# A change to a kernel

A Trainium2 kernel in raw Bass. Each change is traced through the code before it is run; then its result is given, and at the end why.

## The inputs

From the reference program:

~~~python
D_MODEL = 1024
BATCH = 1
SEQ = 512
DEPTH = 1
D_PLE = 256
HEAD_DIM = 64
ROPE_DIM = HEAD_DIM // 4
ROPE_THETA = 500000.0
N_HEADS_A = 8
N_HEADS_B = 8
WIDTH_A = N_HEADS_A * HEAD_DIM
WIDTH_B = N_HEADS_B * HEAD_DIM
N_IDX_HEADS = 8
IDX_DIM = 64
TOPK_MAX = 256
Q_BLOCK = 128
EPS = 1e-6
NEG = -1e30
SPLITS = (WIDTH_A, HEAD_DIM, HEAD_DIM, WIDTH_A,
          N_IDX_HEADS * IDX_DIM, IDX_DIM, N_IDX_HEADS,
          WIDTH_B, WIDTH_B, WIDTH_B, N_HEADS_B, WIDTH_B)
D_IN = sum(SPLITS)
DEPTH_2 = 2
GRID_W = 64
CTX_LEN = 256
D_MIX = D_MODEL
BRANCH_W = D_MIX // 2
A_HEADS = 8
A_QK = BRANCH_W // (2 * A_HEADS)
A_V = 2 * A_QK
CONV_W = 3
C_HEADS = 8
C_HEAD_DIM = BRANCH_W // C_HEADS
NA_KH = 8
NA_KW = 16
D_GROUPS = 8
D_GROUP_W = BRANCH_W // D_GROUPS
ROPE_BASE = 10000.0
N_EVEN = (DEPTH_2 + 1) // 2
N_ODD = DEPTH_2 // 2
EVEN_IN = 8 * BRANCH_W
ODD_IN = 6 * BRANCH_W
_drawn_inputs = setup_inputs
def setup_inputs(seed=0):
    out = dict(first_inputs(seed))
    for name, value in second_inputs(seed + 1).items():
        if name != "x":
            out[name + "_2"] = value
    return out
def setup_inputs(seed=0):
    import zlib
    import numpy as np
    out = dict(_drawn_inputs(seed))
    spreads = {}
    factors = {'g_post': 13.034,
     'g_ple': 17.108,
     'lam_a_2': 64.0,
     'subln_a_2': 34.301,
     'rpb_c_2': 38.17,
     'b_mod_2': 7.485,
     'norm_pre_2': 2.787,
     'norm_post_2': 3.896}
    for name, (base, spread) in spreads.items():
        noise = np.random.default_rng([zlib.crc32(name.encode()), seed]).standard_normal(out[name].shape)
        drawn = base * np.exp(spread * noise) if base else spread * noise
        out[name] = __import__('jax').numpy.asarray(drawn.astype(out[name].dtype))
    for name, factor in factors.items():
        out[name] = (out[name] * factor).astype(out[name].dtype)
    return out
~~~

## The kernel

This version passes the check below. Parts that the changes do not touch are left out, as marked.

~~~python
from contextlib import ExitStack
import numpy as np
import concourse.bass as bass
from concourse import mybir
F32 = mybir.dt.float32
F32R = mybir.dt.float32r
ALU = mybir.AluOpType
ACT = mybir.ActivationFunctionType
AX = mybir.AxisListType
P = 128
S = 512
L = 256
# ... lines 13 to 16 left out
HEADS = 8
# ... lines 18 to 46 left out
COL = {}
_c = 0
for _name, _w in (("g_pre", 8), ("npre0", 8), ("npre1", 8), ("bmod0", 24), ("bmod1", 24), ("c", 8),
                  ("c_ctx", 8), ("conv", 12), ("subln", 1), ("b_forget", 1), ("mask2", 2),
                  ("mask4", 4), ("eps", 1)):
# ... lines 52 to 90 left out
def lay_out(a):
# ... lines 92 to 99 left out
    halves = lambda name, m: {f"{name}{j}": m[:, 512 * j:512 * j + 512] for j in range(m.shape[1] // 512)}
    wm = a["w_merge"][0]
    chunks |= halves("ma", wm[:, :D]) | halves("mb", wm[:, D:])
    chunks |= halves("ba", a["w_branch_a"][0]) | halves("bb", a["w_branch_b"][0])
    second_bb = a["w_in_even_2"][0][:, 2048:2560]
    chunks |= halves("wo", a["w_out"][0]) | halves("ple", a["w_ple"][0]) | halves("pg", a["w_ple_gate"][0])
    for l in range(2):
        chunks |= halves(f"mod{l}_", a["w_mod_2"][l])
    we = a["w_in_even_2"][0]
    for j, n in enumerate(("e_q", "e_k", "e_v", "e_ga", "bb", "cb", "ub", "gc")):
# ... lines 110 to 113 left out
    chunks |= halves("eo", a["w_out_2"][0]) | halves("oo", a["w_out_2"][1]) | halves("dft", dft)
    stream = np.zeros((N_UNITS, P, 512), f)
    for name, units in UNITS.items():
        m = chunks[name]
        stream[units, :, :m.shape[1]] = m.reshape(len(units), P, m.shape[1])
# ... lines 119 to 121 left out
    def put(name, v):
        v = np.asarray(v)
        cols[:v.shape[0], COL[name][0]:COL[name][1]] = v
# ... lines 125 to 136 left out
    put("mask2", (i[:, None] // 64 == np.arange(2)[None, :]).astype(f))
    put("mask4", (i[:, None] // 32 == np.arange(4)[None, :]).astype(f))
# ... lines 139 to 143 left out
    bias = np.full((HEADS, 2, 64, 14, 64), NEG, f)
# ... lines 145 to 148 left out
    out = {
        "stream": stream, "cols": cols, "bias": bias.reshape(HEADS, P, 14 * 64),
# ... lines 151 to 157 left out
    return {n: np.ascontiguousarray(v) for n, v in out.items()}
class Attention:
    def __init__(self, tiles, keys, maps, wide):
        self.tiles, self.keys, self.maps, self.wide = tiles, keys, maps, wide
        self.duos = [(pair, t) for pair in range(HEADS // 2) for t in range(tiles)]
        self.steps = 2 * len(self.duos)
# ... lines 164 to 172 stand in the diff
            return ctx.enter_context(nc.sbuf_tensor(name, shape, dt))
        def sem(name):
            return ctx.enter_context(nc.semaphore(name))
        XH, XL = (sb(n, [P, NK, S], F32R) for n in ("x_high", "x_low"))
        CH, CL = (sb(n, [P, NK, L], F32R) for n in ("ctx_high", "ctx_low"))
        BH, BL = (sb(n, [P, 4, S], F32R) for n in ("b_high", "b_low"))
        KH, KL = (sb(n, [P, 4, S + L], F32R) for n in ("k_high", "k_low"))
        QM = sb("q_masked", [P, 4, 2, S], F32R)
        CT = sb("decay", [HEADS, 2, S], F32R)
# ... lines 182 to 187 left out
        COLS = sb("cols_sb", [P, N_COLS])
# ... lines 189 to 196 left out
        def arena(at, *shape):
            n = int(np.prod(shape))
            assert at + n <= AR_COLS, (at, shape)
            v = AR[:, at:at + n]
            if len(shape) == 2:
                v = v.rearrange("p (a b) -> p a b", a=shape[0])
            if len(shape) == 3:
                v = v.rearrange("p (a b c) -> p a b c", a=shape[0], b=shape[1])
# ... lines 205 to 208 left out
        col = lambda name, k=0: COLS[:, COL[name][0] + k:COL[name][0] + k + 1]
# ... lines 210 to 215 left out
        def sig(name):
            if name not in named:
                named[name] = sem(name)
            return named[name]
        def tile_in(t):
            return sig(f"x_in{t}" if t < ST else f"ctx_in{t - ST}")
        before, begun = {}, {}
# ... lines 223 to 230 left out
        def filled(eng, key):
            b, n = fills[key]
            eng.wait_ge(bank_full[b], n + 1)
            return BANK[b]
        def consumed(eng, key):
            b, n = fills[key]
            eng.wait_ge(bank_free[b], n + 1)
# ... lines 238 to 245 left out
        featc = [("fc", j, L * j, L * j + L) for j in range(2)]
# ... lines 247 to 249 left out
        for n, spec in (("qi qa qb kb ga gb ma0 ma1 mb0 mb1 ba0 ba1 bb0 bb1 n_q gn gd", feat),
                        ("vb wo0 wo1 ple0 ple1 pg0 pg1 ud dft0 dft1 oo0 oo1", tok),
                        ("e_q e_k e_ga cb ub bb gc n_k", feat + featc), ("e_v n_v eo0 eo1", tok + tokc),
                        (" ".join(f"mod{l}_{i}" for l in range(2) for i in range(6)), [("m", 0, 0, 512)])):
            SPEC |= {chunk: spec for chunk in n.split()}
        ATT = {
            "a": Attention(tiles=ST, keys=lambda t: P * (t + 1), maps=1, wide=512),
            "b": Attention(tiles=ST, keys=lambda t: P * (t + 1), maps=1, wide=512),
            "d": Attention(tiles=ST, keys=lambda t: S + L, maps=2, wide=S + L),
            "dc": Attention(tiles=LT, keys=lambda t: L, maps=2, wide=L),
            "n": Attention(tiles=ST, keys=lambda t: S + L, maps=1, wide=S + L),
# ... lines 261 to 273 stand in the diff
            return 2 * m if a.wide > 512 else 2 * (i % 2) + m
        A_X = arena(0, ST, D)
        A_JUNK = arena(4096, D)
        A_MASK = arena(0, 1280)
        A_QA = arena(1280, 4, S)
        A_QB = arena(3328, 4, S)
# ... lines 280 to 282 left out
        A_QI = arena(7744, 4, S)
        A_SCW = arena(7744, 3, S)
        A_SC = arena(9792, 3, S)
# ... lines 286 to 291 left out
        ROPE_A = ([(A_KF[:, i, :], ("keys", i)) for i in range(2)]
                  + [(q[:, j, :], (c, j)) for c, q in (("qi", A_QI), ("qa", A_QA)) for j in range(4)])
        def pt_at(name, d, hh, c0, w):
            places = A_PT if name in "ab" else N_PT if name == "n" else E_PT
            return places[:, 2 * (d % 2) + hh, c0:c0 + w]
# ... lines 297 to 304 left out
        M_JUNK = QM[:, 0, :, :].rearrange("p a n -> p (a n)")
# ... lines 306 to 309 left out
        rows_of = lambda tiles: [tiles[:, t, :] for t in range(tiles.shape[1])]
        G_T = arena(8192, 4, S)
        E_QT = arena(0, 4, S)
        E_QC = arena(2048, 4, L)
# ... lines 314 to 317 left out
        E_P = arena(6144, 4, S + L)
        E_PT = arena(9216, 4, S + L)
# ... lines 320 to 322 left out
        E_Z, E_ZC = arena(3072, 4, S), arena(5120, 4, L)
        E_Y, E_YC = arena(6144, 4, S), arena(8192, 4, L)
        E_ZCP, E_YCP = arena(5120, 2, S), arena(8192, 2, S)
        pair = lambda t: t.rearrange("p (a n) -> p a n", a=2)
# ... lines 327 to 330 left out
        ROPE_E = [(E_QT[:, j, :], ("e_q", j)) for j in range(4)] + [(E_KF[:, j, :], ("e_k", j)) for j in range(4)]
        N_QT = arena(0, 4, S)
        N_V = arena(2048, ST + LT, 512)
        N_B = arena(5120, 2, 14 * 64)
        N_P = arena(6912, 3, S + L)
        N_PT = arena(9216, 4, S + L)
# ... lines 337 to 346 left out
        qm_last = {}
        IDENT_R, CAUSAL_R = MASKR[:, 0, :], MASKR[:, 1, :]
        @block.tensor
        def _(pe):
# ... lines 351 to 371 left out
            X, C, B, CA, MXS = (by_k(*p) for p in ((XH, XL, NK), (CH, CL, NK), (BH, BL, 4), (CHA, CLA, 4), (MX, MX, NK)))
# ... lines 373 to 375 left out
            def unit(chunk, k, x, c=None):
# ... lines 377 to 381 left out
                for i, (kind, j, a, b) in enumerate(spec):
# ... lines 383 to 385 left out
                    if kind == "fc":
                        first, second = slice(a, a + P), slice(a + P, b)
                        for n, (w, r) in enumerate(((wh, hi), (wh, lo), (wl, hi))):
                            pe.matmul(acc[:, 0:L], w[:, first], r, start=(k == 0 and n == 0), stop=False)
                        passes = ((wh[:, second], hi), (wh[:, second], lo), (wl[:, second], hi))
                        o = acc[:, L:2 * L]
# ... lines 392 to 423 left out
            def gemm(chunk, x, c=None, ready=None):
                n = len(UNITS[chunk])
                for k in range(n):
                    if ready:
                        ready(k)
# ... lines 429 to 435 left out
            def turns(name, tiles, src, n_k):
                for k in range(n_k):
                    acc = next_bank((name, k))
                    for t in range(tiles):
                        mm = pe.transpose(acc[:, P * t:P * t + P], src[t][:, P * k:P * k + P], ident)
                    fills_bank(mm, (name, k))
            def turn_pairs(name, src):
                for p in range(NK // 2):
                    acc = next_bank((name, p))
                    for k in range(2):
                        for t in range(LT):
                            c = L * k + P * t
                            mm = pe.transpose(acc[:, c:c + P], src[:, t, P * (2 * p + k):P * (2 * p + k) + P], ident)
                    fills_bank(mm, (name, p))
            def rotate(name, tiles, perm):
                for i, (q, src) in enumerate(tiles):
# ... lines 452 to 460 stand in the diff
                    part = slice(c0, min(c0 + 512, n_keys))
                    passes = [(qh, kh[:, part], c0), (ql, kh[:, part], c0), (qh, kl[:, part], c0), *extra]
                    for n, (l, r, c) in enumerate(passes):
                        mm = pe.matmul(acc[:, c:c + r.shape[-1]], l, r, start=n == 0, stop=n == len(passes) - 1)
                fills_bank(mm, key)
                qm_last[prep] = key
            def attention(name, keys_of, v_of, p_of, pt_of, extra=lambda head, t, w: ()):
                a = ATT[name]
                lead = 1 if a.maps * a.wide > 1024 else 2
# ... lines 470 to 476 stand in the diff
                        return
                    n = a.keys(a.tile(i)) // P
                    pe.wait_ge(sig(f"{name}_p"), i + 1)
# ... lines 480 to 486 left out
                def values(i):
                    d, half = divmod(i - 3, 2)
                    if d < 0:
                        return
                    pr, t = a.duos[d]
                    n, key = a.keys(t) // P, (name, "O", d)
                    middle = (n + 1) // 2
                    if half == 0:
                        for hh in range(2):
                            for c in range(0, n, 4):
                                consumed(pe, (name, "T", 2 * d + hh, c))
                        open_bank(key, 6 + d % 2)
                    acc = BANK[fills[key][0]]
                    for kt in range(*((0, middle) if half == 0 else (middle, n))):
                        for hh in range(2):
                            mm = pe.matmul(acc[64 * hh:64 * hh + 64, 0:P], v_of(2 * pr + hh, kt),
                                           pt_of(d, hh, kt), start=kt == 0, stop=kt == n - 1)
                    if n == 1:
                        if half == 0:
                            fills_bank(mm, key)
                    elif half == 1:
                        fills_bank(mm, key)
                for i in range(lead):
                    for m in range(a.maps):
                        score(i, m)
                for i in range(a.steps):
                    if a.maps == 1:
# ... lines 514 to 521 left out
                turn(a.steps - 1)
                for i in range(a.steps, a.steps + 3):
# ... lines 524 to 527 left out
            gemm("keys", X, ready=turned("xT"))
            gemm("qi", X)
            gemm("qa", X)
            rotate("rope_a", ROPE_A, "perm_a")
            pe.wait_ge(sig("ki_split"), 1)
            for h in range(HEADS):
# ... lines 534 to 540 stand in the diff
                        unit("qb", i // 3, X)
            gemm("kb", X)
            gemm("vb", X)
            pv_a = (lambda head, kt: A_VW[:, kt, 0:64], lambda i: A_P[:, i % 4, :],
                    lambda d, hh, kt: A_PT[:, 2 * (d % 2) + hh, P * kt:P * kt + P])
            attention("a", lambda pr, w: (BH[:, 0, 0:w], BL[:, 0, 0:w]), *pv_a)
# ... lines 547 to 552 left out
            def decay(head, t, w):
                one = MASKR[0:HEADS, 0, head:head + 1].broadcast_to((HEADS, P))
                return ((one, CT[:, 0, 0:w], 0), (one, CT[:, 1, 0:w], 0), (IDENT_R, CAUSAL_R, P * t))
            attention("b", lambda pr, w: (KH[:, pr, 0:w], KL[:, pr, 0:w]),
                      lambda head, kt: A_VB[:, kt, 64 * head:64 * head + 64], *pv_a[1:], extra=decay)
# ... lines 558 to 562 left out
            gemm("ba0", CA, ready=split("oa_lo"))
# ... lines 564 to 566 left out
            gemm("bb0", B, ready=split("ob_lo"))
            gemm("bb1", B)
            gemm("wo0", X, ready=split("mrg_lo"))
# ... lines 570 to 572 left out
            gemm("ple0", B, ready=turned("pT"))
# ... lines 574 to 576 left out
            gemm("pg0", X, ready=turned("x1T"))
# ... lines 578 to 592 left out
            gemm("e_q", X, C, ready=split("x2T_lo"))
# ... lines 594 to 601 left out
            pv = (lambda head, kt: E_V[:, kt, 64 * head:64 * head + 64], lambda i: E_P[:, 2 * (i % 2), :],
                  lambda d, hh, kt: E_PT[:, 2 * (d % 2) + hh, P * kt:P * kt + P])
            keys = lambda pr, w: (KH[:, pr, 0:w], KL[:, pr, 0:w])
            attention("d", keys, *pv)
            attention("dc", keys, *pv)
# ... lines 607 to 614 left out
            mixed = [(BH[:, k, :], BL[:, k, :]) for k in range(4)] + X[4:]
            mixed_c = [(KH[:, k, 0:L], KL[:, k, 0:L]) for k in range(4)] + C[4:]
            gemm("eo0", mixed, mixed_c, ready=lambda k: pe.wait_ge(sig("mix_lo"), 3 * (k // 2) + 3))
# ... lines 618 to 620 left out
            gemm("n_q", X, ready=split("x3T_lo"))
# ... lines 622 to 630 left out
            attention("n", keys, lambda head, kt: N_V[:, kt, 64 * head:64 * head + 64],
                      lambda i: N_P[:, i % 3, :], lambda d, hh, kt: N_PT[:, 2 * (d % 2) + hh, P * kt:P * kt + P])
            for chunk in ("gn", "ud", "gd"):
                gemm(chunk, X)
            gemm("dft0", B, ready=turned("ud"))
# ... lines 636 to 645 left out
            gemm("oo0", mixed, ready=split("nix_lo"))
            gemm("oo1", mixed)
        QUERIES = {"a": A_QA, "b": A_QB, "n": N_QT}
        @block.gpsimd
        def _(pool):
            def low_weights(first, last):
                for u in range(first, last + 1):
# ... lines 653 to 656 left out
                    pool.tensor_tensor(WL[:, u % ROOM, :], RAW[:, g % 2, u % 4, :],
                                       WH[:, u % ROOM, :].bitcast(F32), ALU.subtract).then_inc(w_lo, 1)
            def low_queries(name):
                for head in range(HEADS):
# ... lines 661 to 671 stand in the diff
                last = UNITS[chunk][-1] + ROOM - 1
                low_weights(at, last)
                at = last + 1
                for name in names.split():
                    low_queries(name)
            low_weights(at, N_UNITS - 1)
        @block.sync
        def _(sp):
# ... lines 680 to 685 left out
            sp.dma_start(LAM[:, :], dram["lam"].broadcast_to((P, P))).then_inc(sig("consts_in"), 16)
# ... lines 687 to 695 left out
        def _(act):
            at = [0]
            def high(upto):
                while at[0] <= min(upto, N_UNITS - 1):
                    u = at[0]
# ... lines 701 to 705 left out
                    at[0] += 1
            def ahead(chunk):
                high(UNITS[chunk][-1] + ROOM - 1)
# ... lines 709 to 713 left out
            def rms(name, n, src, ready, junk, c=SSQ, width=D, each=False):
                squares_summed, b = stage("squares_summed", name, n)
                for t in range(n):
                    ready(t)
# ... lines 718 to 720 left out
                    if each:
                        root_made, r = stage("root_made", name, n)
                        act.wait_ge(squares_summed, b + t + 1)
                        act.activation(scr(c + t), scr(c + t), ACT.Sqrt, bias=col("eps"), scale=1.0 / width)\
# ... lines 725 to 729 left out
                act.activation(scr(c, n), scr(c, n), ACT.Sqrt, bias=col("eps"), scale=1.0 / width)\
                   .then_inc(root_made, 1)
            def guest_rows(host):
# ... lines 733 to 737 left out
                else:
                    row = MROW[:, i % 2, :]
                    turned = [m for m in MODS if m not in ((0, 4), (0, 5))]
                    n = turned.index((layer, i))
# ... lines 742 to 752 stand in the diff
                    act.wait_ge(sig("consts_in"), 16 * 5)
            rms("x", ST, lambda t: A_X[:, t, :], x_ready, A_JUNK)
            for n in range(2):
                act.copy(MASKR[:, n, :], SQC[:, n, :]).then_inc(sig("mask_r"), 1)
            high(2)
            for k in range(NK):
                ps = filled(act, ("xT", k))
                act.activation(XH[:, k, :], ps[:, :], ACT.Copy, scale=col("g_pre", k)).then_inc(sig("xT_hi"), 1)
# ... lines 761 to 765 left out
            Z, W1 = A_F[0:HEADS, 0, :], A_F[0:HEADS, 1, :]
            link(act.activation(W1, Z, ACT.Abs))
            act.activation(W1, W1, ACT.Exp, scale=-1.0).then_inc(sig("f_exp"), 1)
# ... lines 769 to 771 left out
            act.copy(CT[:, 0, :], A_F[0:HEADS, 1, :]).then_inc(sig("ct_hi"), 1)
            for c, q, scale in (("qi", A_QI, 1.0), ("qa", A_QA, -0.125)):
                ahead(c)
                for j in range(4):
                    ps = filled(act, (c, j))
                    frees(act.activation(q[:, j, :], ps[:, :], ACT.Copy, scale=scale), (c, j))
            for i in range(2):
                act.wait_ge(sig("rope_a_out"), i + 1)
# ... lines 780 to 786 stand in the diff
                    prep_i(h + 1)
                for t in range(1, ST):
                    i, w = 3 * h + t - 1, P * (t + 1)
# ... lines 790 to 793 left out
                    if i % 3 == 0:
                        high(UNITS["qb"][i // 3] + ROOM - 1)
            for j in range(4):
                ps = filled(act, ("qb", j))
                frees(act.activation(A_QB[:, j, :], ps[:, :], ACT.Copy, scale=0.125), ("qb", j))
# ... lines 799 to 806 left out
            def softmax(name, exps, prep_head, out):
                a = ATT[name]
                for hh in range(2):
                    prep_head(0, hh)
                for m in range(a.maps):
                    exps(0, 0, m)
                for i in range(a.steps):
                    if i + 1 < a.steps:
                        exps(i + 1, a.tile(i + 1), 0)
                    if i:
                        turned_out(name, i - 1)
                    if i + 1 < a.steps:
                        if a.maps == 2:
                            exps(i + 1, a.tile(i + 1), 1)
                        if a.next_preps(i + 1):
                            prep_head(*a.next_preps(i + 1))
                    if i % 2 and i >= 5:
                        values_out(name, (i - 5) // 2, out)
                turned_out(name, a.steps - 1)
                for d in range(len(a.duos) - 2, len(a.duos)):
                    values_out(name, d, out)
            def turned_out(name, i):
                a = ATT[name]
                d, hh = i // 2, i % 2
                if a.wide <= 512 and hh == 1:
# ... lines 832 to 836 left out
                frees(act.copy(pt_at(name, d, hh, 0, w), ps[:, 0:w]), key)
            def values_out(name, d, out):
                key = (name, "O", d)
                ps = filled(act, key)
                frees(act.copy(out(*ATT[name].duos[d]), ps[:, 0:P]), key)
# ... lines 842 to 845 left out
            def exps_a(i, t, m):
                consumed(act, ("a", "S", i, 0))
                w = P * (t + 1)
                act.activation(A_P[:, i % 4, 0:w], A_P[:, i % 4, 0:w], ACT.Exp, bias=scr(NEGMAX + i % 4), scale=-1.0,
                               accum_out=scr(ROWSUM + i % 4)).then_inc(sig("a_exp"), 1)
            def exps_b(i, t, m):
# ... lines 852 to 855 left out
                key = ("b", "S", i, 0)
                ps = BANK[fills[key][0]]
                frees(act.activation(A_P[:, i % 4, 0:w], ps[:, 0:w], ACT.Exp, bias=scr(NEGMAX + i % 4),
# ... lines 859 to 868 stand in the diff
                ahead(c)
                for j in range(4):
                    ps = filled(act, (c, j))
# ... lines 872 to 875 left out
                for j in range(4):
                    act.wait_ge(sig(f"{name}_g"), j + 1)
                    q = A_QA if c == "ga" else A_QB
                    act.copy(hi[:, j, :], q[:, j, :]).then_inc(sig(f"{name}_hi"), 1)
            act.wait_ge(sig("ob_lo"), 4)
            for half, name in enumerate(("ma", "mb")):
                for c in range(2):
                    ahead(f"{name}{c}")
                    for j in range(4):
                        key = (f"{name}{c}", j)
                        ps = filled(act, key)
                        frees(act.activation(M_MG[:, 8 * half + 4 * c + j, :], ps[:, :], ACT.Sigmoid), key)
                    guest_rows(f"{name}{c}")
                for c in range(2):
                    ahead(f"{('ba', 'bb')[half]}{c}")
                    if half:
                        for j in range(4 * c, 4 * c + 4):
                            if c:
                                high(UNITS["wo0"][j - 3] + 1)
# ... lines 895 to 901 left out
            for r, v in enumerate((M_GPOST, M_GPLE)):
                act.dma_start(v, dram["rows"][r:r + 1, :].broadcast_to((P, D))).then_inc(sig("norm_rows_in"), 16)
# ... lines 904 to 913 left out
            for k in range(2):
                ps = filled(act, ("pT", k))
                act.copy(BH[:, k, :], ps[:, :]).then_inc(sig("pT_hi"), 1)
# ... lines 917 to 928 left out
            def affine_pairs(name):
                for p in range(NK // 2):
                    consumed(act, (name, p))
                    act.copy(CH[:, 2 * p:2 * p + 2, :], pair(G_TC[:, p % 2, :])).then_inc(sig(f"{name}_hi"), 1)
# ... lines 933 to 954 left out
            ahead("e_q")
            for i in range(6):
                ps = filled(act, ("e_q", i))
                q = E_QT[:, i, :] if i < 4 else E_QCP[:, i - 4, :]
                frees(act.activation(q, ps[:, :], ACT.Copy, scale=32 ** -0.5), ("e_q", i))
            ahead("e_k")
            for i in range(6):
# ... lines 962 to 964 left out
                else:
                    p = 2 * (i - 4)
                    act.copy(KH[:, p:p + 2, 0:L], pair(ps)).then_inc(sig("kc_hi"), 1)
# ... lines 968 to 971 left out
            for j in range(4):
                act.wait_ge(sig("rope_e_out"), 5 + j)
                act.copy(KH[:, j, L:L + S], E_KF[:, j, :]).then_inc(sig("ke_hi"), 1)
            def exps_two(name):
                def f(i, t, m):
                    w, key, c = ATT[name].keys(t), (name, "S", i, m), 2 * (i % 4) + m
                    if i >= 2 and m == 0:
                        filled(act, (name, "T", i - 2, 4 if w > 512 else 0))
                    act.wait_ge(sig(f"{name}_neg"), 2 * i + m + 1)
                    b = fills[key][0]
# ... lines 982 to 996 stand in the diff
                frees(act.activation(E_RS[:, i, :], ps[:, :], ACT.Sqrt, bias=col("eps"), scale=1.0 / 64), ("ms", i))
            def gates(chunk, name, n, g, done_before):
                ahead(chunk)
                for i in range(n):
# ... lines 1001 to 1003 left out
                    elif done_before is not None:
# ... lines 1005 to 1012 left out
            high_mixed("e_ga_g", [(BH[:, j, :], E_QT[:, j, :]) for j in range(4)],
                       [(KH[:, 2 * p:2 * p + 2, 0:L], pair(E_QCP[:, p, :])) for p in range(2)])
# ... lines 1015 to 1022 left out
            high_mixed("gc_g", [(XH[:, 4 + j, :], E_Y[:, j, :]) for j in range(4)],
                       [(CH[:, 4 + 2 * p:6 + 2 * p, :], pair(E_YCP[:, p, :])) for p in range(2)])
            act.wait_ge(sig("mix_lo"), 12)
            act.dma_start(E_BROW, dram["rows"][4:5, :].broadcast_to((P, D))).then_inc(sig("gate_rows0_in"), 16)
            act.dma_start(E_NROW, dram["rows"][2:3, :].broadcast_to((P, D))).then_inc(sig("gate_rows0_in"), 16)
# ... lines 1028 to 1057 left out
            for i in range(4):
                ps = filled(act, ("n_q", i))
                frees(act.activation(N_QT[:, i, :], ps[:, :], ACT.Copy, scale=0.125), ("n_q", i))
            affine_pairs("c3T")
            ahead("n_k")
            for i in range(6):
                ps = filled(act, ("n_k", i))
                p = 2 * (i - 4)
                hi, k = (KH[:, i, 0:S], ps) if i < 4 else (KH[:, p:p + 2, S:S + L], pair(ps))
# ... lines 1067 to 1071 left out
            def exps_n(i, t, m):
                hh = i % 2
# ... lines 1074 to 1078 left out
                frees(act.activation(p[:, S:], PS[:, 512 * (b + 1):512 * (b + 1) + L], ACT.Exp, bias=scr(NEGMAX + c),
                                     accum_out=scr(ROWSUM + c + 1)), key)
                if t == ST - 1 and i // (2 * ST) + 1 < HEADS // 2:
                    h = 2 * (i // (2 * ST)) + hh
# ... lines 1083 to 1089 stand in the diff
            for j in range(4):
                act.wait_ge(sig("gn_g"), j + 1)
                act.copy(KH[:, j, 0:S], N_QT[:, j, :]).then_inc(sig("nix_hi"), 1)
            ahead("ud")
            for t in range(ST):
                ps = filled(act, ("ud", t))
                act.copy(BH[:, t, :], ps[:, :]).then_inc(sig("ud_hi"), 1)
# ... lines 1097 to 1110 left out
            act.dma_start(N_BROW, dram["rows"][5:6, :].broadcast_to((P, D))).then_inc(sig("gate_rows1_in"), 16)
            act.dma_start(N_NROW, dram["rows"][3:4, :].broadcast_to((P, D))).then_inc(sig("gate_rows1_in"), 16)
# ... lines 1113 to 1115 left out
            act.dma_start(N_QT[:, 0:2, :].rearrange("p a n -> p (a n)"), dram["x3"][P * 3:P * 4, :]).then_inc(sig("x_in3"), 16)
# ... lines 1117 to 1130 left out
        def _(dve):
# ... lines 1132 to 1140 left out
            def rms(name, n, c=SSQ, width=D):
# ... lines 1142 to 1148 left out
                    dve.wait_ge(squares_summed, b + t + 1)
                    dve.tensor_tensor(tile(t), tile(t), gain(t), ALU.mult).then_inc(sig("weighed"), 1)
                weighed[0] += n
            def add_normed(t, o, x, out, name, c=SSQ):
# ... lines 1153 to 1164 stand in the diff
            rms("x", ST)
            for t in range(ST):
                dve.wait_ge(sig(f"x_in{t}"), 16)
                dve.tensor_scalar(A_X[:, t, :], A_X[:, t, :], scr(SSQ + t), None, ALU.mult).then_inc(sig("xn"), 1)
            dve.wait_ge(sig("consts_in"), 16 * 5)
            for k in range(NK):
                ps = filled(dve, ("xT", k))
                dve.wait_ge(sig("xT_hi"), k + 1)
                frees(dve.scalar_tensor_tensor(XL[:, k, :], ps[:, :], col("g_pre", k), XH[:, k, :].bitcast(F32),
                                               ALU.mult, ALU.subtract), ("xT", k))
# ... lines 1175 to 1178 left out
            Z, W1, W2 = (A_F[0:HEADS, n, :] for n in range(3))
            frees(dve.tensor_scalar(Z, ps[0:HEADS, :], col("b_forget")[0:HEADS, :], None, ALU.add), ("keys", 6))
# ... lines 1181 to 1188 left out
            link(dve.scalar_tensor_tensor(Z, Z, 0.0, W1, ALU.min, ALU.subtract))
            dve.tensor_tensor_scan(W1, W2, Z, 0.0, ALU.mult, ALU.subtract).then_inc(sig("f_sum"), 1)
            dve.wait_ge(sig("ct_hi"), 1)
            dve.tensor_tensor(CT[:, 1, :], W1, CT[:, 0, :].bitcast(F32), ALU.subtract).then_inc(sig("ct_lo"), 1)
            dve.wait_ge(sig("consts_in"), 16 * 5)
            def rope(name, i, q, r, width=S):
# ... lines 1195 to 1199 left out
            for i, (q, src) in enumerate(ROPE_A):
# ... lines 1201 to 1204 left out
                if i == 1:
                    for n in range(2):
                        dve.wait_ge(sig("rope_a_out"), n + 1)
                        ins = low(BL[:, n, :], A_KF[:, n, :], BH[:, n, :], "ki_hi", n + 1)
                        if n == 0:
                            link(ins)
                        else:
# ... lines 1212 to 1218 stand in the diff
                    prep_i(h + 1)
                for t in range(1, ST):
                    i, w = 3 * h + t - 1, P * (t + 1)
# ... lines 1222 to 1236 left out
            dve.wait_ge(sig("idx_sum"), 3 * HEADS)
            link(dve.tensor_scalar(A_MASK[:, 0:P], square("causal"), -1.0, None, ALU.mult))
            tiles = [(t, P * (t + 1), A_SC[:, t - 1, 0:P * (t + 1)], A_SCW[:, t - 1, 0:P * (t + 1)],
                      scr(TOP8 + 8 * (t - 1), 8)) for t in range(1, ST)]
            for t, w, sc, work, best in tiles:
                turn_of(t, dve.tensor_tensor(sc[:, P * t:w], sc[:, P * t:w], square("causal"), ALU.add))
            for n in range(TOPK // 8):
                for t, w, sc, work, best in tiles:
                    tile_ready(t)
                    turn_of(t, dve.max(best, work if n else sc))
                for t, w, sc, work, best in tiles:
# ... lines 1248 to 1253 left out
            for t, w, sc, work, best in tiles:
                tile_ready(t)
                link(dve.tensor_scalar(A_MASK[:, mask_at(t):mask_at(t) + w], work, TAKEN / 2, -NEG, ALU.is_gt, ALU.mult))
            def softmax(name, maxima, norm, prep_head=lambda pr, hh: None):
                a = ATT[name]
                for hh in range(2):
                    prep_head(0, hh)
                for m in range(a.maps):
                    maxima(0, 0, m)
                for i in range(a.steps):
                    if i + 1 < a.steps:
                        maxima(i + 1, a.tile(i + 1), 0)
                    norm(i, a.tile(i))
                    if i + 1 < a.steps and a.maps == 2:
                        maxima(i + 1, a.tile(i + 1), 1)
                    if i:
                        turned_out(name, i - 1)
                    if a.next_preps(i + 1):
                        prep_head(*a.next_preps(i + 1))
                turned_out(name, a.steps - 1)
            def turned_out(name, i):
                a = ATT[name]
                d, hh, n = i // 2, i % 2, a.keys(a.tile(i))
                if a.wide <= 512 and hh == 0:
# ... lines 1278 to 1283 left out
                frees(dve.tensor_copy(pt_at(name, d, hh, c, n - c), ps[:, 0:n - c]), key)
# ... lines 1285 to 1296 left out
                def f(i, t):
                    if name == "a":
                        dve.wait_ge(sig("a_exp"), i + 1)
                    else:
                        consumed(dve, (name, "S", i, 0))
                    p = A_P[:, i % 4, 0:P * (t + 1)]
                    link(dve.reciprocal(scr(RINV + i % 4), scr(ROWSUM + i % 4)))
                    dve.tensor_scalar(p, p, scr(RINV + i % 4), None, ALU.mult).then_inc(sig(f"{name}_p"), 1)
                return f
            for v, name in enumerate(("c", "c_ctx")):
# ... lines 1307 to 1311 left out
                dve.tensor_tensor(MX[:, :, 2 * v + 1], sv, MX[:, :, 2 * v].bitcast(F32), ALU.subtract)\
# ... lines 1313 to 1318 left out
            link(dve.tensor_tensor(scr(82), scr(81), scr(80), ALU.subtract))
            link(dve.tensor_scalar(scr(82), scr(82), -LAM_INIT, None, ALU.add))
            link(dve.tensor_scalar(scr(83), col("subln"), 1.0 - LAM_INIT, None, ALU.mult))
            def modulation(layer, parts, rows=None):
                for i in parts:
                    if i < 4:
# ... lines 1325 to 1327 left out
                        frees(dve.tensor_tensor(MC[:, layer, 4 * i:4 * i + 4, :], ps[:, 0:8].rearrange("p (a b) -> p a b", b=2),
                                                COLS[:, b:b + 4].unsqueeze(2).broadcast_to((P, 4, 2)), ALU.add), key)
# ... lines 1330 to 1339 left out
                if 3 in parts:
# ... lines 1341 to 1343 left out
                    link(dve.scalar_tensor_tensor(MC[:, layer, 8:16, :], MC[:, layer, 8:16, :], 1.0,
                                                  COLS[:, a:b].unsqueeze(2).broadcast_to((P, 8, 2)), ALU.add, ALU.mult))
# ... lines 1346 to 1359 left out
            for half, name in enumerate(("ba", "bb")):
                for j in range(8):
                    key = (f"{name}{j // 4}", j % 4)
                    if (half, j) == (1, 0):
                        modulation(0, (3,))
                    ps = filled(dve, key)
                    consumed(dve, (f"{('ma', 'mb')[half]}{j // 4}", j % 4))
                    g = M_MG[:, 8 * half + j, :]
                    frees(dve.tensor_tensor(g, g, ps[:, :], ALU.mult), key)
                    if half:
# ... lines 1370 to 1383 left out
            for k in range(2):
                ps = filled(dve, ("pT", k))
                frees(low(BL[:, k, :], ps[:, :], BH[:, k, :], "pT_hi", k + 1), ("pT", k))
# ... lines 1387 to 1393 left out
            def affine_pairs(name, layer):
                def low_part(p):
                    t = slice(2 * p, 2 * p + 2)
                    low(CL[:, t, :], pair(G_TC[:, p % 2, :]), CH[:, t, :], f"{name}_hi", p + 1)\
                        .then_inc(sig(f"{name}_lo"), 1)
                for p in range(NK // 2):
# ... lines 1400 to 1402 left out
                    for n in range(2):
                        k, c = 2 * p + n, slice(L * n, L * n + L)
# ... lines 1405 to 1422 left out
            def normed_out(name, n, tiles, n_x, signal, place, c=SSQ):
                def one(t):
                    root_of(name, n, t, c)
                    dve.tensor_scalar(place(t), tiles(t), scr(c + t), None, ALU.mult)\
# ... lines 1427 to 1447 left out
            for i in range(2):
                ps = filled(dve, ("e_k", 4 + i))
                p = slice(2 * i, 2 * i + 2)
                frees(low(KL[:, p, 0:L], pair(ps), KH[:, p, 0:L], "kc_hi", i + 1), ("e_k", 4 + i))
            dve.wait_ge(sig("tab_e_in"), 16)
            for i, (q, src) in enumerate(ROPE_E):
                consumed(dve, src)
                if i:
                    dve.wait_ge(sig("rope_e_out"), i)
                rope("rope_e", i, q, E_R)
            for j in range(4):
                dve.wait_ge(sig("rope_e_out"), 5 + j)
                low(KL[:, j, L:L + S], E_KF[:, j, :], KH[:, j, L:L + S], "ke_hi", j + 1).then_inc(sig("ke_lo"), 1)
# ... lines 1461 to 1464 left out
            def max_two(name):
                def f(i, t, m):
                    key, w = (name, "S", i, m), ATT[name].keys(t)
                    filled(dve, key)
                    b = fills[key][0]
                    dve.tensor_reduce(scr(NEGMAX + 2 * (i % 4) + m), PS[:, 512 * b:512 * b + w], AX.X, ALU.max,
                                      negate=True).then_inc(sig(f"{name}_neg"), 1)
                return f
            def norm_two(name):
                def f(i, t):
                    w = ATT[name].keys(t)
                    for m in range(2):
                        consumed(dve, (name, "S", i, m))
                    c = 2 * (i % 4)
                    e = [E_P[:, 2 * (i % 2) + m, 0:w] for m in range(2)]
                    link(dve.reciprocal(scr(RINV + c, 2), scr(ROWSUM + c, 2)))
                    link(dve.tensor_scalar(e[1], e[1], scr(RINV + c + 1), scr(82), ALU.mult, ALU.mult))
# ... lines 1482 to 1494 stand in the diff
                    consumed(dve, (name, "O", d))
            for i, v in enumerate(values):
                dve.tensor_tensor(E_SQ[:, i, :], v, v, ALU.mult).then_inc(sig("sq"), 1)
# ... lines 1498 to 1503 left out
            def gates(chunk, name, tiles, g):
                for i, q in enumerate(tiles):
# ... lines 1506 to 1515 left out
            low_mixed([(BH[:, j, :], BL[:, j, :], E_QT[:, j, :]) for j in range(4)],
                      [(KH[:, 2 * p:2 * p + 2, 0:L], KL[:, 2 * p:2 * p + 2, 0:L], pair(E_QCP[:, p, :])) for p in range(2)], 0)
# ... lines 1518 to 1521 left out
            for i, z in enumerate(zs):
# ... lines 1523 to 1526 left out
                for n, (z, y) in enumerate(zy[i]):
                    w, tile = z.shape[-1], i if i < 4 else 2 * (i - 4) + n
                    tap = lambda n: col("conv", 4 * n + tile)
# ... lines 1530 to 1538 left out
            low_mixed([(XH[:, 4 + j, :], XL[:, 4 + j, :], E_Y[:, j, :]) for j in range(4)],
                      [(CH[:, 4 + 2 * p:6 + 2 * p, :], CL[:, 4 + 2 * p:6 + 2 * p, :], pair(E_YCP[:, p, :])) for p in range(2)], 6)
# ... lines 1541 to 1560 left out
            for i in range(6):
                ps = filled(dve, ("n_k", i))
                p = slice(2 * (i - 4), 2 * (i - 4) + 2)
                part = (slice(None), i, slice(0, S)) if i < 4 else (slice(None), p, slice(S, S + L))
                frees(low(KL[part], ps if i < 4 else pair(ps), KH[part], "nk_hi", i + 1), ("n_k", i))
# ... lines 1566 to 1568 left out
            def max_n(i, t, m):
                hh, pr, c = i % 2, i // (2 * ST), NEGMAX + 2 * (i % 4)
# ... lines 1571 to 1575 left out
                dve.wait_ge(sig(f"bias_in{hh}"), 16 * (pr + 1))
                bias = PAIR_BIAS(hh)[:, 64 * (6 - 2 * t):64 * (14 - 2 * t)]
                link(dve.tensor_tensor_reduce(p[:, 0:S], PS[:, 512 * b:512 * b + S], bias, 1.0, 3 * NEG, ALU.add,
                                              ALU.max, scr(c)))
                link(dve.tensor_reduce(scr(c + 1), PS[:, 512 * (b + 1):512 * (b + 1) + L], AX.X, ALU.max))
# ... lines 1581 to 1589 left out
            softmax("n", max_n, norm_n)
            for d in range(len(ATT["n"].duos)):
                consumed(dve, ("n", "O", d))
            gates("gn", "gn_g", [N_QT[:, j, :] for j in range(4)], N_G)
            for j in range(4):
                low(KL[:, j, 0:S], N_QT[:, j, :], KH[:, j, 0:S], "nix_hi", j + 1).then_inc(sig("nix_lo"), 1)
            for t in range(ST):
                ps = filled(dve, ("ud", t))
                frees(low(BL[:, t, :], ps[:, :], BH[:, t, :], "ud_hi", t + 1), ("ud", t))
# ... lines 1599 to 1617 left out
            for t in range(ST):
                x = N_X[:, t, :] if t < 3 else N_QT[:, 0:2, :].rearrange("p a n -> p (a n)")
# ... lines 1620 to 1634 left out
~~~

## The check

Each version is built for the chip and then run in the instruction-level simulator with its race detector on. The run must end, and the outputs must be finite and agree with the reference within bounds. A version can fail by a data race, a semaphore race, a deadlock, NaN or inf, wrong values, a read of memory that it has not written, or a refusal by the build. The simulator fills memory that was never written with NaN and refuses most reads of bytes that still belong to an earlier tile.

## Change 1, to the kernel above

~~~diff
--- before.py
+++ after.py
@@ -164,9 +164,10 @@
     def tile(self, i):
         return self.duos[i // 2][1]
     def next_preps(self, i):
-        pair, at = divmod(i, 2 * self.tiles)
-        at -= 2 * self.tiles - 2 if self.maps == 2 else 2
-        return (pair + 1, at) if at in (0, 1) and pair + 1 < HEADS // 2 else None
+        length = 4 if self.maps == 2 else 2 * self.tiles
+        group, at = divmod(i, length)
+        at -= 0 if self.maps == 2 else 2
+        return (group + 1, at) if at in (0, 1) and (group + 1) * length < self.steps else None
 def build(nc, dram, out):
     with ExitStack() as ctx:
         def sb(name, shape, dt=F32):
@@ -261,13 +262,22 @@
         }
         PREPS = {}
         n = 0
-        for name, a in (("i", None), *ATT.items()):
+        for name, maps, halves in [("i", 1, 1)] + [(k, a.maps, a.tiles // 2 if a.maps == 2 else 1) for k, a in ATT.items()]:
             PREPS[name] = n
-            n += HEADS * (a.maps if a else 1)
-        def prep_of(name, head, m=0):
-            maps = 1 if name == "i" else ATT[name].maps
-            return PREPS[name] + head * maps + m
-        slot_of = lambda prep: prep % 4
+            n += HEADS * maps * halves
+        QM8 = QM.rearrange("p s a (h n) -> p (s a h n)", h=2).rearrange("p (s a n) -> p s a n", s=8, a=2)
+        def prep_of(name, head, m=0, t=0):
+            if name == "i" or ATT[name].maps == 1:
+                return PREPS[name] + head
+            group = head // 2 * (ATT[name].tiles // 2) + t // 2
+            return PREPS[name] + 4 * group + 2 * (head % 2) + m
+        def masked_place(name, p):
+            place = QM8[:, p % 8] if name != "i" and ATT[name].maps == 2 else QM[:, p % 4]
+            return place[:, 0, :], place[:, 1, :]
+        def place_before(name, p):
+            if name != "i" and ATT[name].maps == 2:
+                return p - 8 if p - 8 >= PREPS["d"] else None
+            return p - 4 if p >= 4 and name != "n" or p - 4 >= PREPS["n"] else None
         def score_bank(a, i, m):
             if a.maps == 1:
                 return i % 4 if a.wide <= 512 else 2 * (i % 2)
@@ -452,9 +462,11 @@
                     consumed(pe, src)
                     acc = next_bank((name, i))
                     fills_bank(pe.matmul(acc[:, :], square(perm), q, start=True, stop=True), (name, i))
-            def scores(key, bank, prep, t, kh, kl, extra=()):
+            def scores(key, bank, name, prep, t, kh, kl, extra=()):
                 pe.wait_ge(sig("qm"), prep + 1)
-                qh, ql = (QM[:, slot_of(prep), n, P * t:P * t + P] for n in range(2))
+                qh, ql = masked_place(name, prep)
+                c = P * t % qh.shape[-1]
+                qh, ql = qh[:, c:c + P], ql[:, c:c + P]
                 n_keys = kh.shape[-1]
                 acc = (open_bank if n_keys <= 512 else open_two)(key, bank)
                 for c0 in range(0, n_keys, 512):
@@ -470,7 +482,7 @@
                 def score(i, m):
                     if i < a.steps:
                         (pr, t), hh = a.duos[i // 2], i % 2
-                        scores((name, "S", i, m), score_bank(a, i, m), prep_of(name, 2 * pr + hh, m), t,
+                        scores((name, "S", i, m), score_bank(a, i, m), name, prep_of(name, 2 * pr + hh, m, t), t,
                                *keys_of(pr, a.keys(t)), extra=extra(2 * pr + hh, t, a.keys(t)))
                 def turn(i):
                     if i < 0:
@@ -534,7 +546,7 @@
                 for t in range(1, ST):
                     i = 3 * h + t - 1
                     w = P * (t + 1)
-                    scores(("i", i), i % 4, prep_of("i", h), t, BH[:, 1, 0:w], BL[:, 1, 0:w])
+                    scores(("i", i), i % 4, "i", prep_of("i", h), t, BH[:, 1, 0:w], BL[:, 1, 0:w])
                     if i == 0:
                         turn[0] = 4
                     if i % 3 == 0:
@@ -661,11 +673,13 @@
                     p = prep_of(name, head)
                     q, masked = QUERIES[name][:, head // 2, :], TAB[:, p % 2, :]
                     pool.wait_ge(sig("qm_hi"), p + 1)
-                    pool.tensor_tensor(masked, q, col("mask2", head % 2).broadcast_to((P, S)), ALU.mult)                        .then_inc(sig("masked"), 1)
+                    pool.tensor_tensor(masked, q, col("mask2", head % 2).broadcast_to((P, S)), ALU.mult)\
+                        .then_inc(sig("masked"), 1)
                     masks[0] += 1
                     pool.wait_ge(sig("masked"), masks[0])
-                    qm = QM[:, slot_of(p), :, :]
-                    pool.tensor_tensor(qm[:, 1, :], masked, qm[:, 0, :].bitcast(F32), ALU.subtract)                        .then_inc(sig("qm"), 1)
+                    high, out = masked_place(name, p)
+                    pool.tensor_tensor(out, masked, high.bitcast(F32), ALU.subtract)\
+                        .then_inc(sig("qm"), 1)
             masks = [0]
             at = 0
             for chunk, names in (("vb", "a b"), ("n_v", "n")):
@@ -742,11 +756,10 @@
                     if n >= 2:
                         filled(act, ("modT", *turned[n - 2]))
                 frees(act.copy(row, ps[0:4, :]), key)
-            def prep(name, head, m, q, mask, width=S):
-                p = prep_of(name, head, m)
-                if p >= 4:
-                    filled(act, qm_last[p - 4])
-                act.activation(QM[:, slot_of(p), 0, 0:width], q, ACT.Copy, scale=mask).then_inc(sig("qm_hi"), 1)
+            def prep(name, p, q, mask):
+                if place_before(name, p) is not None:
+                    filled(act, qm_last[place_before(name, p)])
+                act.activation(masked_place(name, p)[0], q, ACT.Copy, scale=mask).then_inc(sig("qm_hi"), 1)
             def x_ready(t):
                 act.wait_ge(sig(f"x_in{t}"), 16)
                 if t == ST - 1:
@@ -780,7 +793,7 @@
                 act.copy(BH[:, i, :], A_KF[:, i, :]).then_inc(sig("ki_hi"), 1)
             def prep_i(h):
                 act.wait_ge(sig("rope_a_out"), 3 + h // 2)
-                prep("i", h, 0, A_QI[:, h // 2, :], col("mask2", h % 2))
+                prep("i", prep_of("i", h), A_QI[:, h // 2, :], col("mask2", h % 2))
             prep_i(0)
             for h in range(HEADS):
                 if h + 1 < HEADS:
@@ -859,10 +872,10 @@
                                      accum_out=scr(ROWSUM + i % 4)), key)
             def preps_a(pr, hh):
                 act.wait_ge(sig("rope_a_out"), 7 + pr)
-                prep("a", 2 * pr + hh, 0, A_QA[:, pr, :], col("mask2", hh))
+                prep("a", prep_of("a", 2 * pr + hh), A_QA[:, pr, :], col("mask2", hh))
             def preps_b(pr, hh):
                 consumed(act, ("qb", pr))
-                prep("b", 2 * pr + hh, 0, A_QB[:, pr, :], col("mask2", hh))
+                prep("b", prep_of("b", 2 * pr + hh), A_QB[:, pr, :], col("mask2", hh))
             softmax("a", exps_a, preps_a, lambda pr, t: A_QA[:, pr, P * t:P * t + P])
             softmax("b", exps_b, preps_b, lambda pr, t: A_QB[:, pr, P * t:P * t + P])
             for c, name, hi in (("ga", "oa", CHA), ("gb", "ob", BH)):
@@ -982,15 +995,17 @@
                     frees(act.activation(E_P[:, 2 * (i % 2) + m, 0:w], PS[:, 512 * b:512 * b + w], ACT.Exp,
                                          bias=scr(NEGMAX + c), accum_out=scr(ROWSUM + c)), key)
                 return f
-            def preps_two(name, q, width, ready):
-                def f(pr, hh):
+            def preps_two(name, q, ready):
+                def f(group, hh):
+                    pr, half = divmod(group, ATT[name].tiles // 2)
                     ready(pr)
                     for m in range(2):
-                        prep(name, 2 * pr + hh, m, q[:, pr, :], col("mask4", 2 * hh + m), width)
+                        prep(name, prep_of(name, 2 * pr + hh, m, 2 * half), q[:, pr, 2 * P * half:2 * P * half + 2 * P],
+                             col("mask4", 2 * hh + m))
                 return f
-            softmax("d", exps_two("d"), preps_two("d", E_QT, S, lambda pr: act.wait_ge(sig("rope_e_out"), 1 + pr)),
+            softmax("d", exps_two("d"), preps_two("d", E_QT, lambda pr: act.wait_ge(sig("rope_e_out"), 1 + pr)),
                     lambda pr, t: E_QT[:, pr, P * t:P * t + P])
-            softmax("dc", exps_two("dc"), preps_two("dc", E_QC, L, lambda pr: consumed(act, ("e_q", 4 + pr // 2))),
+            softmax("dc", exps_two("dc"), preps_two("dc", E_QC, lambda pr: consumed(act, ("e_q", 4 + pr // 2))),
                     lambda pr, t: E_QC[:, pr, P * t:P * t + P])
             for i in range(6):
                 ps = filled(act, ("ms", i))
@@ -1083,7 +1098,7 @@
                     act.dma_start(PAIR_BIAS(h), dram["bias"][h + 2]).then_inc(sig(f"bias_in{hh}"), 16)
             def preps_n(pr, hh):
                 consumed(act, ("n_q", pr))
-                prep("n", 2 * pr + hh, 0, N_QT[:, pr, :], col("mask2", hh))
+                prep("n", prep_of("n", 2 * pr + hh), N_QT[:, pr, :], col("mask2", hh))
             softmax("n", exps_n, preps_n, lambda pr, t: N_QT[:, pr, P * t:P * t + P])
             gates("gn", "gn_g", 4, N_G, None)
             guest_rows("gn")
@@ -1153,12 +1168,10 @@
                 if t == 0:
                     dve.wait_ge(sig("weighed"), weighed[0])
                 dve.scalar_tensor_tensor(out, o, scr(c + t), x, ALU.mult, ALU.add).then_inc(sig(name), 1)
-            def prep(name, head, m, q, mask, width=S):
-                p = prep_of(name, head, m)
+            def prep(name, p, q, mask):
                 dve.wait_ge(sig("qm_hi"), p + 1)
-                qm = QM[:, slot_of(p), :, 0:width]
-                dve.scalar_tensor_tensor(qm[:, 1, :], q, mask, qm[:, 0, :].bitcast(F32), ALU.mult,
-                                         ALU.subtract).then_inc(sig("qm"), 1)
+                high, out = masked_place(name, p)
+                dve.scalar_tensor_tensor(out, q, mask, high.bitcast(F32), ALU.mult, ALU.subtract).then_inc(sig("qm"), 1)
             def low(out, x, hi, hi_name, n):
                 dve.wait_ge(sig(hi_name), n)
                 return dve.tensor_tensor(out, x, hi.bitcast(F32), ALU.subtract)
@@ -1212,7 +1225,7 @@
                             ins.then_inc(sig("ki_split"), 1)
             def prep_i(h):
                 dve.wait_ge(sig("rope_a_out"), 3 + h // 2)
-                prep("i", h, 0, A_QI[:, h // 2, :], col("mask2", h % 2))
+                prep("i", prep_of("i", h), A_QI[:, h // 2, :], col("mask2", h % 2))
             prep_i(0)
             for h in range(HEADS):
                 if h + 1 < HEADS:
@@ -1482,13 +1495,15 @@
                     dve.scalar_tensor_tensor(e[0], e[0], scr(RINV + c), e[1], ALU.mult, ALU.add)\
                        .then_inc(sig(f"{name}_p"), 1)
                 return f
-            def preps_two(name, q, width):
-                def f(pr, hh):
+            def preps_two(name, q):
+                def f(group, hh):
+                    pr, half = divmod(group, ATT[name].tiles // 2)
                     for m in range(2):
-                        prep(name, 2 * pr + hh, m, q[:, pr, :], col("mask4", 2 * hh + m), width)
+                        prep(name, prep_of(name, 2 * pr + hh, m, 2 * half), q[:, pr, 2 * P * half:2 * P * half + 2 * P],
+                             col("mask4", 2 * hh + m))
                 return f
-            softmax("d", max_two("d"), norm_two("d"), preps_two("d", E_QT, S))
-            softmax("dc", max_two("dc"), norm_two("dc"), preps_two("dc", E_QC, L))
+            softmax("d", max_two("d"), norm_two("d"), preps_two("d", E_QT))
+            softmax("dc", max_two("dc"), norm_two("dc"), preps_two("dc", E_QC))
             values = [E_QT[:, j, :] for j in range(4)] + [E_QCP[:, p, :] for p in range(2)]
             for name in ("d", "dc"):
                 for d in range(len(ATT[name].duos)):
~~~

### Trace

1. The diff, hunk by hunk.
 - `next_preps`: for two-map attentions the period becomes 4 steps and the offset 0; for one-map ones the period stays `2 * tiles` with offset 2.
 - `PREPS`/`prep_of`/`masked_place`/`place_before`: new prep numbers, and a view `QM8` of `q_masked` with eight places of 2 x 256 columns.
 - PE `scores`: takes `name`; its columns are `P * t % qh.shape[-1]`. The two callers are adapted.
 - Pool `low_queries`: uses `masked_place`.
 - Act `prep`: waits on `qm_last[place_before(...)]`; semaphore `qm_hi`. Callers i, a, b, n pass prep numbers.
 - Act `preps_two`: per group of two tiles, 256 columns.
 - DVE `prep`, `prep_i`, `preps_two`: the same; semaphores `qm_hi` (wait) and `qm` (increment).

2. Does `QM8` tile the buffer rightly? `QM` is [P, 4, 2, 512], 4096 elements per partition. Flattened and split as s=8, a=2, n=256, place s covers elements 512s to 512s+511, high in the first 256 and low in the next. Place 7 ends at 4095. All groups are contiguous, so the view is regular, and dim 0 remains the partition. The bounds close.

3. Prep numbers. i: 8 x 1 x 1 gives 0-7. a is 8-15, b 16-23. d has maps 2 and halves 4 // 2 = 2, so 32 preps, 24-55. dc has halves 1, so 16 preps, 56-71. n is 72-79. For d, `prep_of` gives 24 + 4*group + 2*hh + m with group = pr*2 + t//2. Head 0, t=0: 24, 25; head 1: 26, 27; group 1: 28, 29 for hh=0 and 30, 31 for hh=1. Calls made in (group, hh, m) order would therefore be consecutive, which the cumulative waits need.

4. One-map attentions. For a, `length` = 8 and `steps` = 32. At i=2, `divmod(2, 8)` is (0, 2), at becomes 0, and the result is (1, 0); at i=3 it is (1, 1); at i=26, group 3 gives 4*8 < 32 false, hence None. The old formula gave the same. Act's wait is `p - 4` for p >= 4 except in n, where the first four take None. Those follow dc, whose O banks act has taken through `values_out` for the last duo, and the Trainium skill's PSUM page says MATMULs complete in program order, so PE has finished its earlier QM reads. This closes.

5. Reuse of a place inside d. Group g+1 overwrites group g-1 (p-8). Act waits `filled(act, qm_last[p - 8])`, whose key is the last score read of that prep: hh=0 of group g-1 at step 4(g-1)+2. For call i+1 = 4g that is step 4g-2, already scored. The low half is written by DVE after `qm_hi`, so it inherits act's wait. No overwrite before the read is visible there.

6. The first eight d preps have no wait (p-8 < 24). Could b's reads still be pending? Act's `softmax("b", ...)` took every `("b", "O", d)` fill, and PE completes in order, so b's score matmuls are over. `M_JUNK` lies in `QM[:, 0]` and its visible users precede these preps on act. DVE's low write waits for `qm_hi`. That closes.

7. Are all groups of d actually requested? The unmarked, fully printed act `softmax` does `for hh in range(2): prep_head(0, hh)`, then in the loop `if a.next_preps(i + 1): prep_head(*a.next_preps(i + 1))` for i from 0. The smallest argument is thus 1. By hand for d, length 4, offset 0:
 - before the loop: (0, 0), (0, 1), preps 24-27;
 - i=0, argument 1: divmod (0, 1), at 1, returns (1, 1);
 - i=1, argument 2: at 2, None; i=2, argument 3: None;
 - i=3, argument 4: (1, 0), returns (2, 0); i=4: (2, 1).
 A middle trip, argument 16 gives (5, 0). The last, argument 25 gives (7, 1); argument 28 gives 8*4 < 32 false, None.
 The value (1, 0) would come only from argument 0, which no trip supplies. Preps 28 and 29 are never made, on act or on DVE, since DVE's `softmax` uses `next_preps(i + 1)` in the same way.

8. What happens at the skip? Before d, act has made 24 `qm_hi` increments (8 + 8 + 8). The initial preps raise it to 28. At i=0 act calls `preps_two` with (1, 1): p = 30 and 31. `place_before` is 22 and 23, below 24, so no wait; `qm_hi` reaches 30.
 DVE at i=0: `maxima(1, ., 0)`, `norm(0)`, `maxima(1, ., 1)`, then `prep` with p=30: `dve.wait_ge(sig("qm_hi"), p + 1)` asks for 31. The count is 30.

9. Can act supply one more increment later? After i=0, act's i=1 begins with `exps(2, ..., 0)`, which waits `sig("d_neg") >= 2*2 + 0 + 1 = 5`. DVE has raised `d_neg` four times (steps 0 and 1, both maps) and raises the fifth only in its i=1 trip, behind the blocked prep. Act's next `qm_hi` increment, group 2, stands in its trip i=3, behind that wait. Only act's `prep` is shown raising `qm_hi`; Pool's `low_queries` waits on it. So DVE waits on act and act on DVE, on every schedule. PE cannot help: its step 2 scores may fill a bank, but `d_neg` comes from DVE's queue, which the Trainium skill calls strict FIFO.

10. dc would have the same gap at its group 1, but it is never reached. In `scores`, t=3 gives 384 % 256 = 128, correct for the second half.

11. Weighing: a, b and i run as before up to d, and the view, numbering and reuse order hold. The missing (1, 0) request makes the DVE wait for `qm_hi` 31 unmeetable while act stands at `d_neg` 5. This is certain and comes before any value of d is finished. The forecast is a hang in the first trips of attention d.

Verdict before the run: it deadlocks (chance of passing: 3 in 100).

### Result

The version deadlocked.

~~~text
DeadlockException: Deadlock detected!
simulate(): machine quiescent with 14 timeline(s) still parked — deadlock:
  Core 0: DVE waits for ACT, ACT waits for DVE.
  Core 0: DVE is stuck at I-15288 (TensorScalarPtr, kernel.py:1174): qm_hi (Sem150) is 30 and must be >= 31. ACT I-12459 (Activation, kernel.py:762) would add 1, but comes 12 instructions after I-12438, where ACT is stuck; 45 more instructions would add to it.
  Core 0: ACT is stuck at I-12438 (Activation, kernel.py:995): d_neg (Sem196) is 4 and must be >= 5. DVE I-15292 (TensorReduce, kernel.py:1483) would add 1, but comes 2 instructions after I-15288, where DVE is stuck; 59 more instructions would add to it.
  Core 0: PL is stuck at I-103
~~~

## Trying a fix

Step 7 of the trace found it: with offset 0, `next_preps` gives (1, 0) only for argument 0, which neither `softmax` passes. Hence `qm_hi` stays at 30 against 31, and `d_neg` at 4 against 5. Offset 1 supplies arguments 1 and 2, in `dc` as well.

~~~diff
--- before.py
+++ after.py
@@ -167,5 +167,5 @@
         length = 4 if self.maps == 2 else 2 * self.tiles
         group, at = divmod(i, length)
-        at -= 0 if self.maps == 2 else 2
+        at -= 1 if self.maps == 2 else 2
         return (group + 1, at) if at in (0, 1) and (group + 1) * length < self.steps else None
 def build(nc, dram, out):
~~~

Arguments 4g + 1 and 4g + 2 now request both heads of group g + 1, so preps 24 to 55 and 56 to 71 run in order. The place being overwritten belongs to group g - 1, whose last score is step 4g - 1, already taken by act. Queries are read before their outputs replace them. What remains is a fault that the hang hid, in `dc` or at the change of layout into `n`; the counts there close, so passing is likely. Chance of passing: 90 in 100.

The patched version passed the check.

The patch cures the fault: each group is requested once, in order, and the run bears out the counts for `d`, `dc` and the layout change into `n`. It keeps the eight places and the half-row preps, and adds no wait. Later groups are asked for one trip later than offset 0 would ask. `dc` shares the line, so no other place needs mending. The patched version was not run on a chip.

## Why change 1 failed

The deciding rule comes from the code: a cumulative wait for `p + 1` counts increments, and it stands for prep `p` only if every lower-numbered prep has raised the count, so the schedule may skip none. Before the change the two-map requests came from arguments 6 and 7 of 8 in `d` and 2 and 3 of 4 in `dc`, which loops that begin at argument 1 do reach. A chip would hang as well (not run), since no instruction that could raise either count stands ahead of the stuck ones.

The trace in hindsight. The forecast was right. Step 7 decided it by running the loop's arguments from 1, and steps 8 and 9 reached the message's counts.

Step 6 rests on left-out lines where it says of `M_JUNK` that "its visible users precede these preps on act": only its definition is printed. Step 8 is loose where it says that `place_before` is 22 and 23: those are the values of `p - 8`, and the function returns None for them, so its conclusion of no wait stands.

The failing run does not test the gap in `dc` that step 10 names. The changed line closes it too, as `dc` uses the same function, and the patched version ran through it.

To carry over. When a change renumbers work counted by a cumulative semaphore and shifts the schedule that requests it, list the requests from the loop's first argument, here `i + 1` = 1, and check that no number is skipped.
